# A change to a kernel

A Trainium2 kernel in raw Bass. Each change is traced through the code before it is run; then its result is given, and at the end why.

## The inputs

From the reference program:

~~~python
D_MODEL = 1024
BATCH = 1
SEQ = 512
DEPTH = 2
N_MIXERS = 4
HEAD_DIM = 64
ROPE_THETA = 10000.0
NORM_EPS = 1e-6
PLE_DIM = 256
Q_BLOCK = 128
NEG_INF = -1e30
DIFF_HEADS = D_MODEL // (2 * HEAD_DIM)
DIFF_VDIM = 2 * HEAD_DIM
DIFF_IN = 4 * DIFF_HEADS * HEAD_DIM + DIFF_HEADS * DIFF_VDIM
DIFF_OUT = DIFF_HEADS * DIFF_VDIM
DIFF_LAMBDA_STD = 0.1
NSA_HEADS = D_MODEL // HEAD_DIM
NSA_GROUPS = 4
NSA_CMP_LEN = 32
NSA_CMP_STRIDE = 16
NSA_CMP_HIDDEN = 128
NSA_SLC_BLOCK = 64
NSA_TOPN = 16
NSA_N_LOCAL = 2
NSA_WINDOW = 512
NSA_Q_CHUNK = 16
NSA_FORCE_BONUS = 1e4
NSA_IN = NSA_HEADS * HEAD_DIM + 6 * NSA_GROUPS * HEAD_DIM + 3 * NSA_HEADS
NSA_OUT = NSA_HEADS * HEAD_DIM
MOBA_HEADS = D_MODEL // HEAD_DIM
MOBA_BLOCK = 256
MOBA_TOPK = 3
MOBA_Q_CHUNK = 8
MOBA_IN = 3 * MOBA_HEADS * HEAD_DIM
MOBA_OUT = MOBA_HEADS * HEAD_DIM
DIL_PATTERNS = ((128, 1), (512, 4), (2048, 16))
DIL_HEADS = 8
DIL_Q_BLOCK = 64
DIL_IN = len(DIL_PATTERNS) * 3 * DIL_HEADS * HEAD_DIM
~~~

The reference program's inputs, by name, type and shape:

~~~text
x: float32 [1, 512, 1024]
p: float32 [2, 1, 512, 256]
positions: int32 [1, 512]
norm_gains: float32 [2, 4, 1024]
ple_norm_g: float32 [2, 1024]
ple_gate_w: float32 [2, 1024, 1024]
ple_proj_w: float32 [2, 256, 1024]
ffn_w_up: float32 [2, 1024, 5632]
ffn_conv_w: float32 [2, 3, 5632]
ffn_conv_b: float32 [2, 5632]
ffn_w_down: float32 [2, 2816, 1024]
diff_w_in: float32 [1, 1024, 3072]
diff_w_out: float32 [1, 1024, 1024]
diff_lam_q1: float32 [1, 64]
diff_lam_k1: float32 [1, 64]
diff_lam_q2: float32 [1, 64]
diff_lam_k2: float32 [1, 64]
diff_subln_g: float32 [1, 128]
nsa_w_in: float32 [1, 1024, 2608]
nsa_w_out: float32 [1, 1024, 1024]
nsa_ck_pos: float32 [1, 32, 64]
nsa_ck_w1: float32 [1, 32, 64, 128]
nsa_ck_w2: float32 [1, 128, 64]
nsa_cv_pos: float32 [1, 32, 64]
nsa_cv_w1: float32 [1, 32, 64, 128]
nsa_cv_w2: float32 [1, 128, 64]
moba_w_in: float32 [0, 1024, 3072]
moba_w_out: float32 [0, 1024, 1024]
dil_w_in: float32 [0, 1024, 4608]
dil_w_out: float32 [0, 512, 1024]
~~~

## The kernel

This version passes the check below. Parts that the changes do not touch are left out, as marked.

~~~python
from contextlib import ExitStack, contextmanager
import math
import numpy as np
import concourse.bass as bass
import concourse.mybir as mybir
F32 = mybir.dt.float32
F32R = mybir.dt.float32r
BF16 = mybir.dt.bfloat16
I32 = mybir.dt.int32
ALU = mybir.AluOpType
ACT = mybir.ActivationFunctionType
AX = mybir.AxisListType
P = 128
SEQ = 512
D = 1024
TT = SEQ // P
KT = D // P
HEAD = 64
HALF = D // 2
# ... lines 20 to 25 left out
DIFF_HEADS = D // (2 * HEAD)
LAMBDA_INIT = 0.8 - 0.6 * math.exp(-0.3 * 0)
GROUPS = 4
GHEADS = D // HEAD // GROUPS
CMP_LEN = 32
CMP_STRIDE = 16
N_CMP = (SEQ - CMP_LEN) // CMP_STRIDE + 1
N_PAD = 32
CMP_HIDDEN = 128
FF = 2816
FT = FF // P
PLE = 256
RING = 4
RAW = 2
PLAN, _at = {}, 0
# ... lines 41 to 44 left out
    PLAN[_name] = _at
# ... lines 46 to 56 left out
class Chain:
    def __init__(self, engine, sem):
        self.engine, self.sem, self.base, self.n = engine, sem, 0, 0
    def step(self, ins):
        ins.then_inc(self.sem, 1)
        self.n += 1
    def link(self, ins):
        self.step(ins)
        self.engine.wait_ge(self.sem, self.base + self.n)
    @contextmanager
    def loop(self, start, end, per):
        before = self.base + self.n
        with self.engine.Fori(start, end) as i:
            self.base, self.n = before + per * (i - start), 0
            yield i
            assert self.n == per, (self.n, per)
        self.base, self.n = before + per * (end - start), 0
def trunk(nc, x_in, w_in, const_in, gain_in, conv_in, subln_in, lam_in, pos_in, pT_in, w1_in,
          cpos_in, w2_in, out):
    ctx = ExitStack()
    with ctx:
        def sb(name, shape, dt=F32, on=ctx):
            return on.enter_context(nc.sbuf_tensor(name, shape, dt))
        x = sb("x", [P, TT, D])
        nT_hi = sb("nT_hi", [P, KT, SEQ], F32R)
        nT_lo = sb("nT_lo", [P, KT, SEQ], F32R)
        w_raw = [sb(f"w_raw{i}", [P, D]) for i in range(RAW)]
        w_hi = [sb(f"w_hi{i}", [P, D], F32R) for i in range(RING)]
# ... lines 85 to 88 left out
        g_post = sb("g_post", [P, D])
        xn = sb("xn", [P, D])
# ... lines 91 to 99 left out
        yst = sb("yst", [P, 3, TT])
# ... lines 101 to 104 left out
        y0 = sb("y0", [P, TT, HALF])
# ... lines 106 to 119 left out
        (V, oT0_hi, oT0_lo, qT0, qT1, kT0, kT1, sh, t1, t2, pr, amix, pT, o_raw, o_nrm, o_sq) = overlay(
            ("V", [P, TT, D], F32), ("oT0_hi", [P, KT, SEQ], F32R), ("oT0_lo", [P, KT, SEQ], F32R),
            ("qT0", [P, SEQ], F32), ("qT1", [P, SEQ], F32), ("kT0", [P, SEQ], F32), ("kT1", [P, SEQ], F32),
            ("sh", [P, SEQ], F32), ("t1", [P, SEQ], F32), ("t2", [P, SEQ], F32),
            ("pr", [P, 2, 2, SEQ], F32), ("amix", [P, 2, SEQ], F32), ("pT", [P, 2, SEQ], F32),
            ("o_raw", [P, TT, P], F32), ("o_nrm", [P, TT, P], F32), ("o_sq", [P, TT, P], F32))
# ... lines 126 to 133 left out
        (oT1_hi, oT1_lo, kcmp, Vblk, gates, w1, zb, hid_k, hid_v, cpos, w2, ksh, kt1, kt2, kr) = overlay(
            *keep1, ("w1", [P, CMP_LEN, CMP_HIDDEN], F32), ("zb", [P, GROUPS, N_CMP, CMP_LEN], F32),
            ("hid_k", [P, GROUPS, N_PAD], F32), ("hid_v", [P, GROUPS, N_PAD], F32),
            ("cpos", [P, CMP_LEN], F32), ("w2", [P, 2, HEAD], F32),
            ("ksh", [HEAD, SEQ], F32), ("kt1", [HEAD, SEQ], F32), ("kt2", [HEAD, SEQ], F32),
            ("kr", [HEAD, SEQ], F32))
# ... lines 140 to 151 left out
        banks_a = ctx.enter_context(nc.psum_tensor("banks_a", [P, 4, 512], F32))
        banks_b = ctx.enter_context(nc.psum_tensor("banks_b", [P, 4, 512], F32))
        A, B = [banks_a[:, n, :] for n in range(4)], [banks_b[:, n, :] for n in range(4)]
# ... lines 155 to 171 left out
        S = {n: ctx.enter_context(nc.semaphore(n)) for n in names}
# ... lines 173 to 176 left out
        def _(sp):
            def load(u, slot, turn_):
                sp.dma_start(w_raw[slot][:, :], w_in[u]).then_inc(S[f"w_in{slot}"], 16)
# ... lines 180 to 191 left out
            for t in range(TT):
                sp.wait_ge(S["x_updated"], 4 * (3 * LAYERS - 1) + t + 1)
# ... lines 194 to 196 left out
        def _(pool):
            chain = Chain(pool, S["chain_pool"])
# ... lines 199 to 212 left out
            def o_rinv(h):
# ... lines 214 to 216 left out
                for n in range(NEWTON):
# ... lines 218 to 220 left out
                    last = pool.tensor_tensor(y, y, e, ALU.mult)
                    if n < NEWTON - 1:
                        link(last)
                last.then_inc(S["orinv_done"], 1)
# ... lines 225 to 236 left out
        def _(act):
            chain = Chain(act, S["chain_act"])
            link = chain.link
            def signal(ins, name, value):
                ins.then_inc(S[name], 1)
                act.wait_ge(S[name], value)
            def w_high(u, i=0, per=0):
                if u >= UNITS:
                    return
                if u >= RING:
                    act.wait_ge(S["units_done"], u + 1 - RING + per * i)
                act.wait_ge(S[f"w_in{u % RAW}"], 16 * (u // RAW + 1) + 16 * (per // RAW) * i)
                act.activation(w_hi[u % RING][:, :], w_raw[u % RAW][:, :], ACT.Copy).then_inc(S["w_hi_done"], 1)
            def stats(q, t):
                if q == 0:
                    act.wait_ge(S["x_in"], 16 * TT)
                else:
                    act.wait_ge(S["x_updated"], 4 * (q - 1) + t + 1)
                link(act.activation(junk[:, :], x[:, t, :], ACT.Square, accum_out=ss[:, t:t + 1]))
                signal(act.activation(std[:, t:t + 1], ss[:, t:t + 1], ACT.Sqrt, bias=eps[:, :], scale=1.0 / D),
                       "std_done", 4 * q + t + 1)
            def nT_high(q, t):
                for b in range(2):
                    act.wait_ge(S["xT_done"], 8 * q + 2 * t + b + 1)
                    signal(act.activation(nT_hi[:, 4 * b:4 * b + 4, tok(t)],
                                          B[b][:, :].rearrange("p (k n) -> p k n", k=4), ACT.Copy),
                           "nhi_done", 8 * q + 2 * t + b + 1)
            def gains(q, r):
                if q:
                    act.wait_ge(S["nlo_done"], 8 * q)
                act.dma_start(g_pre[:, :], gain_in[GAINS * (q // 3) + 2 * (q % 3), :, :]).then_inc(S["gain_in"], 16)
# ... lines 268 to 276 stand in the diff
                    link(act.activation(junk[:, 0:HALF], y0[:, t, :], ACT.Square, accum_out=yss[:, 0, t:t + 1]))
                    link(act.activation(yst[:, 0, t:t + 1], yss[:, 0, t:t + 1], ACT.Identity, bias=eps[:, :],
                                        scale=1.0 / D))
                for k in range(n // 2, n - 4):
                    w_high(U + k + RING)
                def y_std(t):
                    if t < TT - 1:
                        act.wait_ge(S["tile_done"], 3 * phase + t + 1)
                    else:
                        act.wait_ge(S["units_done"], U + n)
                    link(act.activation(junk[:, 0:HALF], A[t][:, :], ACT.Square, accum_out=yss[:, 1, t:t + 1]))
                    signal(act.activation(yst[:, 1, t:t + 1], yss[:, 1, t:t + 1], ACT.Sqrt,
                                          bias=yst[:, 0, t:t + 1], scale=1.0 / D), "ystd_done", 4 * r + t + 1)
                y_std(0)
# ... lines 291 to 302 stand in the diff
                def pair(i, p, peeled):
                    j = 2 * i + p
                    slot = (U + 2 * p) % RING
                    del slot
                    if not peeled:
                        act.wait_ge(S["hlo_done"], FT * layer + j - 1)
                    def affine(v, dst, bank):
                        act.wait_ge(S["units_done"], U + 2 * j + v + 1)
                        f = j + v * FT
                        signal(act.activation(dst, bank[:, :], ACT.Identity, bias=conv[:, bass.ds(4 * f + 3, 1)],
                                              scale=conv[:, bass.ds(4 * f + 2, 1)]),
                               "aff_done", 2 * FT * layer + 2 * j + v + 1)
                    affine(0, y0[:, p, :], A[2 * p])
                    w_high(U + RING + 2 * p, i, RING)
                    affine(1, y0[:, 2 + p, :], A[2 * p + 1])
                    act.wait_ge(S["gateconv_done"], FT * layer + j + 1)
                    signal(act.activation(y0[:, p, :], y0[:, p, :], ACT.Gelu_apprx_tanh), "gelu_done",
                           FT * layer + j + 1)
                    w_high(U + RING + 2 * p + 1, i, RING)
                    act.wait_ge(S["h_done"], FT * layer + j + 1)
                    signal(act.activation(hT_hi[:, bass.ds(j, 1), :].rearrange("p a n -> p (a n)"),
                                          y0[:, 2 + p, :], ACT.Copy), "hhi_done", FT * layer + j + 1)
# ... lines 325 to 331 left out
            def embed(layer, q, phase):
                Ua, Up, Ub = (PLAN[f"gate{layer}a"], PLAN[f"ple{layer}"], PLAN[f"gate{layer}b"])
                act.wait_ge(S["units_done"], Ua)
# ... lines 335 to 339 left out
                def sigmoid(half, t, bank):
                    signal(act.activation(sg[:, t, :], bank[t][:, :], ACT.Sigmoid), "sig_done",
# ... lines 342 to 344 left out
                for k in range(2):
                    w_high(Up + k + RING)
                def second(t):
                    if t < TT - 1:
                        act.wait_ge(S["tile_done"], 3 * phase + t + 1)
                    else:
                        act.wait_ge(S["units_done"], Ub + 4)
                    act.wait_ge(S["xhalf_done"], 4 * layer + t + 1)
                    sigmoid(1, t, B)
                if layer == LAYERS - 1:
                    for t in range(TT):
                        second(t)
                    return
                second(0)
                stats(q, 0)
# ... lines 360 to 374 stand in the diff
            gains(0, 0)
            act.dma_start(pos_i[:, :], pos_in).then_inc(S["pos_in"], 16)
            act.dma_start(lam_v[:, :, :], lam_in).then_inc(S["lamv_in"], 16)
            act.dma_start(subg[:, :], subln_in).then_inc(S["sub_in"], 16)
            act.dma_start(conv[:, :], conv_in[0, :, :]).then_inc(S["conv_in"], 16)
            act.wait_ge(S["consts_ready"], 4)
            stats(0, 0)
            w_high(0)
            stats(0, 1)
            w_high(1)
            nT_high(0, 0)
            stats(0, 2)
            w_high(2)
            nT_high(0, 1)
            stats(0, 3)
            w_high(3)
# ... lines 391 to 430 left out
            def head(h, p, first=False, last=False, i=0, per=0, u=0):
# ... lines 432 to 440 left out
                if not last:
                    w_high(u, i, per)
# ... lines 443 to 445 left out
                if not last:
                    w_high(u + 1, i, per)
                p_turned(h, 3)
            UH = PLAN["qk"] + RING
            w_high(UH)
            w_high(UH + 1)
            act.wait_ge(S["lam_ready"], 1)
            head(0, 0, first=True, u=UH + 2)
            with chain.loop(0, (DIFF_HEADS - 2) // 2, 2) as i:
                for p in range(2):
# ... lines 456 to 464 stand in the diff
            gains(3, 2)
            act.dma_start(conv[:, :], conv_in[1, :, :]).then_inc(S["conv_in"], 16)
            embed(0, 3, 2)
            act.dma_start(w1[:, :, :], w1_in).then_inc(S["cmpw_in"], 16)
# ... lines 469 to 471 left out
            for k in range(GROUPS + 1):
                w_high(PLAN["cmp"] + RING + k)
            act.wait_ge(S["units_done"], PLAN["branch"] + 1)
            signal(act.activation(gates[:, :, :], B[2][:, 0:TT * 48].rearrange("p (t n) -> p t n", t=TT), ACT.Sigmoid),
# ... lines 476 to 488 left out
            def goT_high(pair):
                act.wait_ge(S["goT_done"], pair + 1)
                signal(act.activation(oT1_hi[:, bass.ds(pair, 1), :].rearrange("p a n -> p (a n)"),
                                      A[2][:, :], ACT.Copy), "goThi_done", pair + 1)
            def group(g, first, i=0, u=0, per=0):
                def step(h, qt):
                    return 16 * g + 4 * h + qt
                def gexps(h, qt):
                    n = (qt + 1) * P
                    for c in range(2):
                        act.wait_ge(S["gnegmax_done"], step(h, qt) + 1)
                        if not (first and h == 0 and qt < 2):
                            act.wait_ge(S["gT_done"], 2 * step(h, qt) - 2)
# ... lines 502 to 505 left out
                def gp_turned(h, qt):
                    n = (qt + 1) * P
                    act.wait_ge(S["gT_done"], 2 * step(h, qt) + 1)
                    if not (first and h == 0 and qt < 2):
                        act.wait_ge(S["gpv_done"], step(h, qt) - 1)
# ... lines 511 to 552 left out
        def _(dve):
            chain = Chain(dve, S["chain_dve"])
            link = chain.link
            def signal(ins, name, value):
                ins.then_inc(S[name], 1)
                dve.wait_ge(S[name], value)
            def prepare(q, t):
                if t:
                    dve.wait_ge(S["xT_done"], 8 * q + 2 * t)
                else:
                    dve.wait_ge(S["gain_in"], 16 * (q + 1))
                dve.wait_ge(S["std_done"], 4 * q + t + 1)
                link(dve.reciprocal(rinv[:, t:t + 1], std[:, t:t + 1]))
                signal(dve.scalar_tensor_tensor(xn[:, :], x[:, t, :], rinv[:, t:t + 1], g_pre[:, :], ALU.mult,
                                                ALU.mult), "xn_done", 4 * q + t + 1)
            def nT_low(q, t):
                for b in range(2):
                    dve.wait_ge(S["nhi_done"], 8 * q + 2 * t + b + 1)
                    signal(dve.tensor_tensor(nT_lo[:, 4 * b:4 * b + 4, tok(t)],
                                             B[b][:, :].rearrange("p (k n) -> p k n", k=4),
                                             nT_hi[:, 4 * b:4 * b + 4, tok(t)].bitcast(F32), ALU.subtract),
                           "nlo_done", 8 * q + 2 * t + b + 1)
            def output_norm(r, phase, name, n, q):
                U = PLAN[name]
                dve.wait_ge(S["units_done"], U + n // 2)
                for t in range(TT):
                    signal(dve.tensor_copy(y0[:, t, :], B[t][:, :]), "y0_done", 4 * r + t + 1)
                dve.wait_ge(S["gpost_in"], 16 * (r + 1))
                def update(t):
                    if t:
                        dve.wait_ge(S["xT_done"], 8 * q + 2 * t)
                    dve.wait_ge(S["ystd_done"], 4 * r + t + 1)
                    link(dve.reciprocal(yst[:, 2, t:t + 1], yst[:, 1, t:t + 1]))
                    link(dve.scalar_tensor_tensor(xn[:, 0:HALF], y0[:, t, :], yst[:, 2, t:t + 1],
                                                  g_post[:, 0:HALF], ALU.mult, ALU.mult))
                    link(dve.scalar_tensor_tensor(xn[:, HALF:D], A[t][:, :], yst[:, 2, t:t + 1],
                                                  g_post[:, HALF:D], ALU.mult, ALU.mult))
                    signal(dve.tensor_tensor(x[:, t, :], x[:, t, :], xn[:, :], ALU.add), "x_updated",
# ... lines 591 to 601 stand in the diff
                link(dve.stream_shuffle(s_, bank[rows, :], [(n + 16) % 32 for n in range(32)]))
                link(dve.tensor_tensor(b_, s_, sinT[rows, :], ALU.mult))
                signal(dve.tensor_tensor(dst, a_, b_, ALU.add), name, value)
            def mlp(layer, name):
                U = PLAN[name]
                del U
                def pair(i, p):
                    j = 2 * i + p
                    def taps(v, dst, bank):
                        f = j + v * FT
                        dve.wait_ge(S["aff_done"], 2 * FT * layer + 2 * j + v + 1)
                        link(dve.scalar_tensor_tensor(dst[:, 1:SEQ], bank[:, 0:SEQ - 1], conv[:, bass.ds(4 * f + 1, 1)],
                                                      dst[:, 1:SEQ], ALU.mult, ALU.add))
                        last = dve.scalar_tensor_tensor(dst[:, 2:SEQ], bank[:, 0:SEQ - 2], conv[:, bass.ds(4 * f, 1)],
                                                        dst[:, 2:SEQ], ALU.mult, ALU.add)
                        signal(last, ("gateconv_done", "conv_done")[v], FT * layer + j + 1)
                    taps(0, y0[:, p, :], A[2 * p])
                    taps(1, y0[:, 2 + p, :], A[2 * p + 1])
                    dve.wait_ge(S["gelu_done"], FT * layer + j + 1)
                    signal(dve.tensor_tensor(y0[:, 2 + p, :], y0[:, 2 + p, :], y0[:, p, :], ALU.mult), "h_done",
                           FT * layer + j + 1)
                    dve.wait_ge(S["hhi_done"], FT * layer + j + 1)
                    signal(dve.tensor_tensor(hT_lo[:, bass.ds(j, 1), :].rearrange("p a n -> p (a n)"), y0[:, 2 + p, :],
                                             hT_hi[:, bass.ds(j, 1), :].rearrange("p a n -> p (a n)").bitcast(F32),
                                             ALU.subtract), "hlo_done", FT * layer + j + 1)
# ... lines 627 to 630 left out
            def embed(layer, q, phase):
# ... lines 632 to 635 left out
                dve.wait_ge(S["units_done"], Up + 1)
                for t in range(TT):
                    dve.wait_ge(S["sig_done"], 8 * layer + t + 1)
                    link(dve.tensor_tensor(sg[:, t, :], sg[:, t, :], B[t][:, :], ALU.mult))
                    signal(dve.tensor_tensor(x[:, t, 0:HALF], x[:, t, 0:HALF], sg[:, t, :], ALU.add), "xhalf_done",
                           4 * layer + t + 1)
                dve.wait_ge(S["units_done"], Up + 2)
                def second(t):
                    dve.wait_ge(S["sig_done"], 8 * layer + 4 + t + 1)
                    link(dve.tensor_tensor(sg[:, t, :], sg[:, t, :], A[t][:, :], ALU.mult))
                    signal(dve.tensor_tensor(x[:, t, HALF:D], x[:, t, HALF:D], sg[:, t, :], ALU.add), "x_updated",
                           4 * phase + t + 1)
                if layer == LAYERS - 1:
                    for t in range(TT):
                        second(t)
                    return
                second(0)
                prepare(q, 0)
                second(1)
                prepare(q, 1)
                nT_low(q, 0)
                second(2)
                prepare(q, 2)
                nT_low(q, 1)
                second(3)
                prepare(q, 3)
                nT_low(q, 2)
                nT_low(q, 3)
            dve.memset(eps[:, :], EPS).then_inc(S["consts_ready"], 1)
            dve.wait_ge(S["consts_in"], 16)
            dve.tensor_copy(ident[:, :], const[:, C_IDENT:C_IDENT + P]).then_inc(S["consts_ready"], 1)
            dve.tensor_copy(ident_b[:, :], const[:, C_IDENT:C_IDENT + P]).then_inc(S["consts_ready"], 1)
            dve.tensor_copy(causal_b[:, :], const[:, C_CAUSAL:C_CAUSAL + P]).then_inc(S["consts_ready"], 1)
            dve.wait_ge(S["consts_ready"], 4)
            prepare(0, 0)
            prepare(0, 1)
            nT_low(0, 0)
            prepare(0, 2)
            nT_low(0, 1)
            prepare(0, 3)
            nT_low(0, 2)
            nT_low(0, 3)
            dve.wait_ge(S["pos_in"], 16)
            link(dve.tensor_copy(ang[:, :], pos_i[:, :]))
            link(dve.tensor_scalar(ang[:, :], ang[:, :], const[:, C_INV:C_INV + 1], None, ALU.mult))
# ... lines 681 to 701 left out
            for half in range(2):
                dve.wait_ge(S["units_done"], PLAN["v"] + 4 * (half + 1))
# ... lines 704 to 706 left out
            def maxima(h, qt, scores, negmax, step):
                n = (qt + 1) * P
                dve.wait_ge(S[scores], 2 * step + 2)
# ... lines 710 to 745 left out
            def head_rope(h, p, k):
                dve.wait_ge(S["units_done"], PLAN["qk"] + 2 * h + k + 1)
# ... lines 748 to 785 left out
            for g in range(GROUPS):
                dve.wait_ge(S["units_done"], PLAN["cmp"] + g + 1)
# ... lines 788 to 802 left out
            def goT_low(pair):
                dve.wait_ge(S["goThi_done"], pair + 1)
# ... lines 805 to 808 left out
            def group(g, first):
                def step(h, qt):
                    return 16 * g + 4 * h + qt
                U = PLAN["group"]
# ... lines 813 to 817 left out
                def gp_turned(h, qt):
                    n = (qt + 1) * P
                    dve.wait_ge(S["gT_done"], 2 * step(h, qt) + 2)
                    signal(dve.tensor_copy(gpT[:, qt % 2, 1, 0:n], A[3][:, 0:n]), "gpTv_done", step(h, qt) + 1)
                def post(h):
# ... lines 823 to 826 left out
                    dve.wait_ge(S["gpv_done"], step(h, TT - 1) + 1)
                    og4 = og[:, :, :].rearrange("p t (b n) -> p b t n", b=2)
                    for c in range(2):
                        ins = dve.tensor_tensor(og4[:, c, :, :], A[c].rearrange("p (t n) -> p t n", t=TT)[:, :, 0:HEAD],
# ... lines 831 to 837 left out
                for n, dst in enumerate((KK, Qa[0], Qa[1])):
                    dve.wait_ge(S["units_done"], U + 4 * g + (n + 1))
# ... lines 840 to 853 left out
                def blocks():
# ... lines 855 to 857 left out
                    dve.wait_ge(chain.sem, chain.base + chain.n)
                    signal(dve.tensor_reduce(cst[:, 1, :], pc[:, :, :, :].rearrange(flat), AX.X, ALU.add), "cp_done",
                           g + 1)
                def blocks_out():
# ... lines 862 to 868 left out
                    dve.wait_ge(chain.sem, chain.base + chain.n)
# ... lines 870 to 893 left out
            output_norm(2, 3, "out1", 8, 4)
            mlp(1, "up1")
            output_norm(3, 4, "down1", FT, 5)
            embed(1, None, 5)
        @block.tensor
        def _(pe):
            def weights(u, u0=None):
                pe.wait_ge(S["w_lo_done"], u)
            def transpose(dst, src):
                return pe.matmul(dst, src, ident[:, :], start=True, stop=True, is_transpose=True)
            def transposes(q, t):
                pe.wait_ge(S["xn_done"], 4 * q + t + 1)
                if t:
                    pe.wait_ge(S["nlo_done"], 8 * q + 2 * t)
                for b in range(2):
# ... lines 909 to 923 stand in the diff
                    w = (w_hi, w_lo, w_hi)[pas][slot]
                    a = (lhs_hi, lhs_hi, lhs_lo)[pas]
                    m = pe.matmul(bank[:, :], a[:, kk, tok(t)], w[:, c * HALF:(c + 1) * HALF],
                                  start=(kk, pas) == (0, 0), stop=(kk, pas) == (n_k - 1, 2))
                return m
            def by_unit(U, units, banks, lhs_hi, lhs_lo, n_k, before=None):
                for n in units:
# ... lines 931 to 987 stand in the diff
                    for t in range(TT):
                        if half:
                            pe.wait_ge(S["sig_done"], 8 * layer + t + 1)
                        for c in range(2):
                            m = tokens(banks[t], (Up + half) % RING, c, pe_hi, pe_lo, c, t, 2)
# ... lines 993 to 1008 stand in the diff
            pe.wait_ge(S["nlo_done"], 8)
            by_unit(PLAN["v"], range(4), A, nT_hi, nT_lo, KT)
            by_unit(PLAN["v"], range(4, 8), B, nT_hi, nT_lo, KT)
            def project(h, part, p, U0):
                k = part // 3
                if part % 3 == 0:
                    pe.wait_ge(S["w_lo_done"], PLAN["qk"] + 2 * h + k + 1)
                    if not (isinstance(h, int) and h == 0):
                        pe.wait_ge(S["rope_done"], 2 * h + k - 1)
                m = features(A[k], (PLAN["qk"] + 2 * p + k) % RING, nT_hi, nT_lo, part % 3)
                if part % 3 == 2:
                    m.then_inc(S["units_done"], 1)
# ... lines 1021 to 1046 left out
            def turn_o(h):
                pe.wait_ge(S["onrm_done"], h + 1)
                for t in range(TT):
                    m = transpose(A[2][:, tok(t)], o_nrm[:, t, :])
                m.then_inc(S["oT_done"], 1)
            def head(h, p, first=False, last=False):
# ... lines 1053 to 1068 left out
                if not first:
                    turn_o(h - 1)
                    pe.wait_ge(S["oTlo_done"], h)
# ... lines 1072 to 1077 left out
            for part in range(6):
                project(0, part, 0, None)
            pe.wait_ge(S["v_done"], 8)
            head(0, 0, first=True)
            with pe.Fori(0, (DIFF_HEADS - 2) // 2) as i:
# ... lines 1083 to 1099 stand in the diff
            for t in range(TT):
                for k in range(KT):
                    for pas in range(3):
                        w = (w_hi, w_lo, w_hi)[pas][slot]
                        a = (nT_hi, nT_hi, nT_lo)[pas]
                        m = pe.matmul(B[2][:, 48 * t:48 * t + 48], a[:, k, tok(t)], w[:, k * P:k * P + 48],
                                      start=(k, pas) == (0, 0), stop=(k, pas) == (KT - 1, 2))
            m.then_inc(S["units_done"], 1)
            pe.wait_ge(S["cmpw_in"], 48)
            pe.wait_ge(S["zb_done"], 4 * GROUPS)
            for el in range(CMP_LEN):
                for kv in range(2):
                    rows = slice(HEAD * kv, HEAD * kv + HEAD)
                    m = pe.matmul(B[kv][:, 0:GROUPS * N_CMP], w1[rows, el, :], zb[rows, :, :, el],
# ... lines 1114 to 1117 left out
            pe.matmul(B[3][0:HEAD, 0:P], w2[:, 0, :], hid_k[:, :, :].rearrange("p g n -> p (g n)"), start=True,
                      stop=True).then_inc(S["kv_done"], 1)
            for g in range(GROUPS):
                m = pe.matmul(B[3][0:N_PAD, P + HEAD * g:P + HEAD * g + HEAD], hid_v[:, g, :], w2[:, 1, :],
                              start=True, stop=True)
            m.then_inc(S["kv_done"], 1)
            pe.wait_ge(S["kvc_done"], GHEADS)
            def gturn_o(pair):
                pe.wait_ge(S["opair_done"], 2 * pair + 2)
# ... lines 1127 to 1133 stand in the diff
                U = PLAN["group"]
                for n in range(4):
                    weights(4 * g + (U + n + 1))
                    if n < 2 and not first:
                        pe.wait_ge(S["gprobs_done"], 32 * g)
# ... lines 1139 to 1144 stand in the diff
                for t in range(TT):
                    for h in range(GHEADS):
                        q = (Qa, Qx)[h % 2][h // 2]
                        m = pe.matmul(A[1][:, (t * GHEADS + h) * N_PAD:(t * GHEADS + h + 1) * N_PAD],
                                      q[0:HEAD, tok(t)], kcmp[:, bass.ds(g, 1), :].rearrange("p a n -> p (a n)"),
# ... lines 1150 to 1155 left out
                def cturn():
                    pe.wait_ge(S["cp_done"], g + 1)
                    pe.wait_ge(S["gpTv_done"], step(0, 1) + 1)
# ... lines 1159 to 1161 left out
                def cvalues():
                    pe.wait_ge(S["cpTc_done"], g + 1)
                    pe.wait_ge(S["gpTa_done"], step(0, 2) + 1)
                    pe.wait_ge(S["gpTv_done"], step(0, 2) + 1)
# ... lines 1166 to 1169 left out
                def gscores(h, qt):
# ... lines 1171 to 1173 left out
                    else:
                        pe.wait_ge(S["gprobs_done"], 2 * step(h, qt) - 2)
# ... lines 1176 to 1182 left out
                def gturn(h, qt):
                    pe.wait_ge(S["gprobs_done"], 2 * step(h, qt) + 2)
                    if not (first and h == 0 and qt == 0):
                        pe.wait_ge(S["gpTa_done"], step(h, qt))
                        pe.wait_ge(S["gpTv_done"], step(h, qt))
# ... lines 1188 to 1191 left out
                def gvalues(h, qt):
                    pe.wait_ge(S["gpTa_done"], step(h, qt) + 1)
                    pe.wait_ge(S["gpTv_done"], step(h, qt) + 1)
# ... lines 1195 to 1209 left out
                for n, (h, qt) in enumerate(seq):
# ... lines 1211 to 1216 left out
                        cturn()
                        pe.wait_ge(S["cpTc_done"], g + 1)
                    if n == 2:
                        cvalues()
                        pe.wait_ge(S["oc_done"], 2 * g + 2)
# ... lines 1222 to 1233 stand in the diff
def by_features(w):
    k, n = w.shape
    return w.reshape(k // P, P, n // P, P).transpose(2, 1, 0, 3).reshape(n // P, P, D)
def by_tokens(w):
    k = w.shape[0]
    return w.reshape(k // (2 * P), 2, P, 2, HALF).transpose(3, 0, 2, 1, 4).reshape(-1, P, D)
# ... lines 1240 to 1242 left out
def pack(i):
    H = 2 * DIFF_HEADS * HEAD
    dw = i["diff_w_in"][0]
    units = [by_tokens(dw[:, 2 * H:])]
    q, k = by_features(rotary(dw[:, :H])), by_features(rotary(dw[:, H:2 * H]))
    units.append(np.stack([q, k], 1).reshape(-1, P, D))
# ... lines 1249 to 1251 left out
    part = {n: nw[:, at[j]:at[j + 1]] for j, n in enumerate(("kc", "vc", "ks", "vs", "kw", "vw"))}
    for n in ("kc", "ks", "kw"):
        part[n] = rotary(part[n])
    pair = lambda a, b, g: np.concatenate([part[a][:, g * HEAD:(g + 1) * HEAD], part[b][:, g * HEAD:(g + 1) * HEAD]], 1)
    for layer in range(LAYERS):
# ... lines 1257 to 1271 left out
def constants():
# ... lines 1273 to 1280 left out
    last = np.arange(N_PAD) * CMP_STRIDE + CMP_LEN - 1
# ... lines 1282 to 1314 left out
~~~

## The check

Each version is built for the chip and then run in the instruction-level simulator with its race detector on. The run must end, and the outputs must be finite and agree with the reference within bounds. A version can fail by a data race, a semaphore race, a deadlock, NaN or inf, wrong values, a read of memory that it has not written, or a refusal by the build. The simulator fills memory that was never written with NaN and refuses most reads of bytes that still belong to an earlier tile.

## Change 1, to the kernel above

~~~diff
--- before.py
+++ after.py
@@ -268,9 +268,9 @@
                 if r is not None:
                     act.dma_start(g_post[:, :], gain_in[GAINS * (r // 2) + 1 + 2 * (r % 2), :, :])\
                         .then_inc(S["gpost_in"], 16)
-            def output_norm(r, phase, name, n, q):
+            def output_norm(r, phase, name, n, q, asked=0):
                 U = PLAN[name]
-                for k in range(n // 2):
+                for k in range(asked, n // 2):
                     w_high(U + k + RING)
                 for t in range(TT):
                     act.wait_ge(S["y0_done"], 4 * r + t + 1)
@@ -291,12 +291,16 @@
                 stats(q, 0)
                 for t in range(1, TT):
                     y_std(t)
-                    nT_high(q, t - 1)
+                    if t == TT - 1:
+                        nT_high(q, 1)
+                        w_high(U + n + 2)
                     stats(q, t)
-                w_high(U + n)
-                w_high(U + n + 1)
-                nT_high(q, TT - 1)
-                w_high(U + n + 2)
+                    if t == 2:
+                        nT_high(q, 0)
+                        w_high(U + n)
+                        w_high(U + n + 1)
+                nT_high(q, 2)
+                nT_high(q, 3)
                 w_high(U + n + 3)
             def mlp(layer, name):
                 U = PLAN[name]
@@ -360,15 +364,15 @@
                 second(1)
                 stats(q, 1)
                 second(2)
+                stats(q, 2)
                 nT_high(q, 0)
-                stats(q, 2)
+                w_high(Ub + 4)
+                w_high(Ub + 5)
                 second(3)
                 nT_high(q, 1)
+                w_high(Ub + 6)
                 stats(q, 3)
-                w_high(Ub + 4)
-                w_high(Ub + 5)
                 nT_high(q, 2)
-                w_high(Ub + 6)
                 nT_high(q, 3)
                 w_high(Ub + 7)
             act.dma_start(const[:, :], const_in).then_inc(S["consts_in"], 16)
@@ -456,9 +460,10 @@
                     head(2 * i + (p + 1), (p + 1) % 2, i=i, per=4, u=UH + 4 + 2 * p)
             head(DIFF_HEADS - 1, 1, last=True)
             o_out(DIFF_HEADS - 1)
+            w_high(PLAN["out0"] + RING)
             oT_high(DIFF_HEADS - 1)
             gains(1, None)
-            output_norm(0, 0, "out0", 8, 1)
+            output_norm(0, 0, "out0", 8, 1, asked=1)
             gains(2, 1)
             mlp(0, "up0")
             output_norm(1, 1, "down0", FT, 2)
@@ -591,11 +596,14 @@
                            4 * phase + t + 1)
                 update(0)
                 prepare(q, 0)
-                for t in range(1, TT):
+                update(1)
+                prepare(q, 1)
+                for t in range(2, TT):
                     update(t)
-                    nT_low(q, t - 1)
+                    nT_low(q, t - 2)
                     prepare(q, t)
-                nT_low(q, TT - 1)
+                nT_low(q, 2)
+                nT_low(q, 3)
             def rope(bank, dst, name, value, rows=slice(0, P), tmp=None):
                 s_, a_, b_ = tmp
                 chain.step(dve.tensor_tensor(a_, bank[rows, :], cosT[rows, :], ALU.mult))
@@ -909,15 +917,15 @@
                     for k in range(4):
                         m = transpose(B[b][:, k * P:(k + 1) * P], xn[:, (4 * b + k) * P:(4 * b + k + 1) * P])
                     m.then_inc(S["xT_done"], 1)
-            def features(bank, slot, rhs_hi, rhs_lo, part=None, n_k=KT):
-                steps = [(k, pas) for k in range(n_k) for pas in range(3)]
+            def features(bank, slot, rhs_hi, rhs_lo, part=None, cols=slice(0, SEQ)):
+                steps = [(k, pas) for k in range(KT) for pas in range(3)]
                 if part is not None:
                     steps = steps[8 * part:8 * part + 8]
                 for k, pas in steps:
                     w = (w_hi, w_hi, w_lo)[pas][slot]
                     r = (rhs_hi, rhs_lo, rhs_hi)[pas]
-                    m = pe.matmul(bank[:, :], w[:, k * P:(k + 1) * P], r[:, k, :], start=(k, pas) == (0, 0),
-                                  stop=(k, pas) == (n_k - 1, 2))
+                    m = pe.matmul(bank[:, cols], w[:, k * P:(k + 1) * P], r[:, k, cols], start=(k, pas) == (0, 0),
+                                  stop=(k, pas) == (KT - 1, 2))
                 return m
             def tokens(bank, slot, c, lhs_hi, lhs_lo, kk, t, n_k):
                 for pas in range(3):
@@ -931,57 +939,71 @@
                     weights(U + n + 1)
                     if before:
                         before(n)
-                    for c in range(2):
-                        kk = 2 * n + c - (n_k if 2 * n >= n_k else 0)
-                        for t in range(TT):
-                            m = tokens(banks[t], (U + n) % RING, c, lhs_hi, lhs_lo, kk, t, n_k)
-                    m.then_inc(S["units_done"], 1)
-            def by_tile(U, units, banks, lhs_hi, lhs_lo, n_k, between, free=None):
+                    of_tiles(U, n, range(TT), banks, lhs_hi, lhs_lo, n_k).then_inc(S["units_done"], 1)
+            def of_tiles(U, n, tiles, banks, lhs_hi, lhs_lo, n_k):
+                for c in range(2):
+                    kk = 2 * n + c - (n_k if 2 * n >= n_k else 0)
+                    for t in tiles:
+                        m = tokens(banks[t], (U + n) % RING, c, lhs_hi, lhs_lo, kk, t, n_k)
+                return m
+            def by_tile(U, units, banks, lhs_hi, lhs_lo, n_k, within, free=None):
                 weights(U + units[-1] + 1)
                 for t in range(TT):
                     if free:
                         free(t)
                     for n in units:
-                        for c in range(2):
-                            kk = 2 * n + c - (n_k if 2 * n >= n_k else 0)
-                            m = tokens(banks[t], (U + n) % RING, c, lhs_hi, lhs_lo, kk, t, n_k)
+                        if n == units[2]:
+                            within(t)
+                        m = of_tiles(U, n, (t,), banks, lhs_hi, lhs_lo, n_k)
                         if t == TT - 1:
                             m.then_inc(S["units_done"], 1)
                     if t < TT - 1:
                         m.then_inc(S["tile_done"], 1)
-                    between(t)
+            def cross(U, q, part):
+                pe.wait_ge(S["nlo_done"], 8 * q + 4)
+                weights(U + 1)
+                part(0, 0)
+                transposes(q, 2)
+                weights(U + 2)
+                part(1, 0)
+                transposes(q, 3)
+                weights(U + 3)
+                part(2, 0)
+                pe.wait_ge(S["nlo_done"], 8 * q + 8)
+                for n in range(3):
+                    part(n, 1).then_inc(S["units_done"], 1)
+            def feature_part(U):
+                return lambda n, m: features(A[n], (U + n) % RING, nT_hi, nT_lo, cols=slice(256 * m, 256 * m + 256))
+            def feature_start(U, q):
+                cross(U, q, feature_part(U))
+                weights(U + 4)
+                features(A[3], (U + 3) % RING, nT_hi, nT_lo).then_inc(S["units_done"], 1)
             def output(U, n, q, lhs_hi, lhs_lo, n_k, r, before=None):
                 by_unit(U, range(n // 2), B, lhs_hi, lhs_lo, n_k, before)
                 by_unit(U, range(n // 2, n - 4), A, lhs_hi, lhs_lo, n_k)
-                def between(t):
-                    if t == 1:
-                        pe.wait_ge(S["y0_done"], 4 * r + 4)
-                    if t:
-                        transposes(q, t - 1)
-                by_tile(U, range(n - 4, n), A, lhs_hi, lhs_lo, n_k, between)
-                transposes(q, TT - 1)
+                def within(t):
+                    if t >= 2:
+                        if t == 2:
+                            pe.wait_ge(S["y0_done"], 4 * r + 4)
+                        transposes(q, t - 2)
+                by_tile(U, range(n - 4, n), A, lhs_hi, lhs_lo, n_k, within)
             def mlp(layer, name, q):
                 U = PLAN[name]
-                pe.wait_ge(S["nlo_done"], 8 * q + 8)
-                def pair(i, p, peeled):
-                    if not peeled:
-                        pe.wait_ge(S["conv_done"], FT * layer + 2 * i + (p - 1))
-                    for v in range(2):
-                        weights(U + (2 * p + v + 1) + 4 * i)
-                        features(A[2 * p + v], (U + 2 * p + v) % RING, nT_hi, nT_lo).then_inc(S["units_done"], 1)
-                for p in range(2):
-                    pair(0, p, True)
+                feature_start(U, q)
                 with pe.Fori(1, FT // 2) as i:
                     for p in range(2):
-                        pair(i, p, False)
+                        pe.wait_ge(S["conv_done"], FT * layer + 2 * i + (p - 1))
+                        for v in range(2):
+                            weights(U + (2 * p + v + 1) + 4 * i)
+                            features(A[2 * p + v], (U + 2 * p + v) % RING, nT_hi, nT_lo).then_inc(S["units_done"], 1)
             def down(layer, name, q, r):
                 def hidden(n):
                     pe.wait_ge(S["hlo_done"], FT * layer + min(2 * n + 2, FT))
                 output(PLAN[name], FT, q, hT_hi, hT_lo, FT, r, hidden)
             def embed(layer, q, after_q):
                 Ua, Up, Ub = PLAN[f"gate{layer}a"], PLAN[f"ple{layer}"], PLAN[f"gate{layer}b"]
-                pe.wait_ge(S["nlo_done"], 8 * after_q + 8)
-                by_unit(Ua, range(4), A, nT_hi, nT_lo, KT)
+                cross(Ua, after_q, lambda n, m: of_tiles(Ua, n, (2 * m, 2 * m + 1), A, nT_hi, nT_lo, KT))
+                by_unit(Ua, (3,), A, nT_hi, nT_lo, KT)
                 pe.wait_ge(S["pelo_done"], layer + 1)
                 for half, banks in enumerate((B, A)):
                     weights(Up + half + 1)
@@ -993,16 +1015,12 @@
                     m.then_inc(S["units_done"], 1)
                 def free(t):
                     pe.wait_ge(S["xhalf_done"], 4 * layer + t + 1)
-                def between(t):
-                    if q is None:
-                        return
-                    if t == 2:
-                        pe.wait_ge(S["sig_done"], 8 * layer + 6)
-                        transposes(q, 0)
-                    if t == 3:
-                        for n in range(1, TT):
-                            transposes(q, n)
-                by_tile(Ub - 4, range(4, 8), B, nT_hi, nT_lo, KT, between, free)
+                def within(t):
+                    if q is not None and t >= 2:
+                        if t == 2:
+                            pe.wait_ge(S["sig_done"], 8 * layer + 6)
+                        transposes(q, t - 2)
+                by_tile(Ub - 4, range(4, 8), B, nT_hi, nT_lo, KT, within, free)
             pe.wait_ge(S["consts_ready"], 4)
             for t in range(TT):
                 transposes(0, t)
@@ -1083,17 +1101,16 @@
                 for p in range(2):
                     head(2 * i + (p + 1), (p + 1) % 2)
             head(DIFF_HEADS - 1, 1, last=True)
-            turn_o(DIFF_HEADS - 1)
-            pe.wait_ge(S["oTlo_done"], DIFF_HEADS)
-            output(PLAN["out0"], 8, 1, oT0_hi, oT0_lo, KT, 0)
+            def last_head(n):
+                if n == 2:
+                    turn_o(DIFF_HEADS - 1)
+                if n == 3:
+                    pe.wait_ge(S["oTlo_done"], DIFF_HEADS)
+            output(PLAN["out0"], 8, 1, oT0_hi, oT0_lo, KT, 0, last_head)
             mlp(0, "up0", 1)
             down(0, "down0", 2, 1)
             embed(0, 3, 2)
-            pe.wait_ge(S["nlo_done"], 8 * 3 + 8)
-            U = PLAN["cmp"]
-            for g in range(GROUPS):
-                weights(U + g + 1)
-                features(A[g], (U + g) % RING, nT_hi, nT_lo).then_inc(S["units_done"], 1)
+            feature_start(PLAN["cmp"], 3)
             U = PLAN["branch"]
             weights(U + 1)
             slot = U % RING
@@ -1127,7 +1144,6 @@
                 for t in range(TT):
                     m = transpose(A[2][:, tok(t)], opair[:, t, :])
                 m.then_inc(S["goT_done"], 1)
-                pe.wait_ge(S["goTlo_done"], pair + 1)
             def group(g, first):
                 def step(h, qt):
                     return 16 * g + 4 * h + qt
@@ -1139,6 +1155,7 @@
                     features(B[n], (U + n) % RING, nT_hi, nT_lo).then_inc(S["units_done"], 1)
                     if n == 1 and not first:
                         gturn_o(2 * g - 1)
+                        pe.wait_ge(S["goTlo_done"], 2 * g)
                 pe.wait_ge(S["gqx_done"], 2 * g + 2)
                 if not first:
                     pe.wait_ge(S["oread_done"], 8 * g)
@@ -1222,12 +1239,17 @@
                     if (h, qt) == (2, 2):
                         pe.wait_ge(S["gpTa_done"], step(2, 2) + 1)
                         gturn_o(2 * g)
+                        pe.wait_ge(S["goTlo_done"], 2 * g + 1)
                 gvalues(*seq[-1])
             group(0, True)
             with pe.Fori(1, GROUPS) as g:
                 group(g, False)
-            gturn_o(2 * GROUPS - 1)
-            output(PLAN["out1"], 8, 4, oT1_hi, oT1_lo, KT, 2)
+            def last_pair(n):
+                if n == 1:
+                    gturn_o(2 * GROUPS - 1)
+                if n == 3:
+                    pe.wait_ge(S["goTlo_done"], 2 * GROUPS)
+            output(PLAN["out1"], 8, 4, oT1_hi, oT1_lo, KT, 2, last_pair)
             mlp(1, "up1", 4)
             down(1, "down1", 5, 3)
             embed(1, None, 5)
~~~

### Trace

1. The hunks, in the diff's order.
 - ACT `output_norm`: new `asked`; `nT_high(q, 0)` moves after `stats(q, 2)`, `nT_high(q, 1)` after `y_std(3)`, and the `w_high` calls move earlier.
 - ACT `embed`: `stats(q, 2)` now stands before `nT_high(q, 0)`; `w_high(Ub + 4..6)` move.
 - ACT top level: `w_high(PLAN["out0"] + RING)` goes before `oT_high(7)`, with `asked=1`.
 - DVE `output_norm`: `update(1)`, `prepare(q, 1)` are peeled; `nT_low(q, t - 2)` follows `update(t)`.
 - PE `features`: gains `cols`, loses `n_k`.
 - PE: `of_tiles`, `within` inside `by_tile`, `cross`, `feature_part`, `feature_start`; `output`, `mlp` and `embed` use them. Banks A, B; semaphores nlo_done, xT_done, units_done, tile_done.
 - PE `embed`: `within` replaces `between`.
 - PE top level: `last_head` places `turn_o(7)` at n == 2; `feature_start(PLAN["cmp"], 3)`.
 - PE group: the `goTlo_done` wait leaves `gturn_o` and goes to its callers; `last_pair` for out1.

2. `w_high(out0 + 4)` before `oT_high(7)`. Its wait is units_done >= out0 + 4 + 1 - 4 = out0 + 1, which is PE's unit 0. Does unit 0 need `oT_high(7)`? With n_k = 8, unit n covers kk = 2n and 2n + 1, so units 0, 1, 2 read kk 0 to 5 and unit 3 reads kk 6 and 7. The hook places `turn_o(7)` before unit 2 and `pe.wait_ge(S["oTlo_done"], DIFF_HEADS)` before unit 3. Unit 0 needs neither, so no cycle arises here. `asked=1` then gives out0 + 5, +6, +7, and no unit is requested twice.

3. Unit 0 of out0 now writes B[0..3] before any wait on `onrm_done`. Does something of head 7 still read a B bank, such as the value output behind `o_raw`? The bank of the value matmul and the lines that evacuate it are left out, so this stays undecided.

4. PE output, `by_tile` with units 4..7 for out0, q = 1, r = 0. Tiles 0 and 1 run with no transposes, and tile_done rises to 1 and 2. In tile 2, `within(2)` runs before unit 6: it waits y0_done >= 4, then `transposes(1, 0)`. In tile 3, `within(3)` runs `transposes(1, 1)` before unit 6, after units 4 and 5 have been signalled.

5. ACT in the same phase. `y_std(0)` and `y_std(1)` need tile_done 1 and 2, which PE gives without help. `y_std(2)` needs tile_done 3, at the end of PE's tile 2. The later `w_high(U + n)` needs units_done U + 5 and `w_high(U + n + 1)` needs U + 6: units 4 and 5 in tile 3, both before `within(3)`. These two waits alone close without a cycle.

6. DVE in the same phase, traced with numbers. xT_done stands at 8 after q = 0, nlo_done at 8, x_updated at 0.
 - `update(0)`: ystd_done 1; x_updated becomes 1. `prepare(1, 0)`: std_done 5; xn_done becomes 5.
 - PE `transposes(1, 0)`: `pe.wait_ge(S["xn_done"], 4 * q + t + 1)` = 5 passes; t is 0, so no nlo_done wait; xT_done becomes 10.
 - `update(1)`: `dve.wait_ge(S["xT_done"], 8 * q + 2 * t)` = 10 passes; x_updated becomes 2. `prepare(1, 1)`: xT_done 10 and std_done 6; xn_done becomes 6.
 - Loop t = 2: `update(2)` first waits xT_done >= 8 + 4 = 12. The two increments from 10 to 12 can come only from `transposes(1, 1)`.

7. Can `transposes(1, 1)` run then? Its lines are unchanged: `if t:` and `pe.wait_ge(S["nlo_done"], 8 * q + 2 * t)`, which is nlo_done >= 10. nlo_done is raised by `nT_low`; 9 and 10 come from `nT_low(1, 0)`. In the new DVE order that call is `nT_low(q, t - 2)` with t = 2, behind `update(2)` in the same stream. `update(2)` waits xT_done 12. So DVE waits for PE, and PE for an instruction behind DVE's wait. DVE's wait is the first thing in `update(2)`, so no reordering frees it: the stream of an engine passes its waits in program order.

8. Could the cycle be escaped by another increment of xT_done or nlo_done? xT_done is raised in `transposes`, twice a call; the next call in PE's stream is the blocked one. nlo_done's printed increment is in `nT_low`. Under the old order `nT_low(q, 0)` stood before `prepare(q, 1)` and before `update(2)`, and so nlo_done reached 10 before xT_done 12 was asked for. The escape does not exist.

9. The ACT side of the same phase. After `y_std(2)`, `stats(1, 2)` waits `x_updated >= 4 * (q - 1) + t + 1` = 3, given by DVE's `update(2)`. `nT_high(1, 0)` stands after it, and `nT_low(1, 0)` needs its nhi_done 9. So a second cycle exists: `update(2)` waits for `transposes(1, 1)`, that for nlo_done 10, that for nhi_done, and that for `update(2)`. Moving only one engine's lines back would not have freed the phase: with DVE's alone this cycle stays, with ACT's alone that of steps 6 to 8.

10. Embed, q = 3, phase 2. ACT: `second(2)`, then `stats(3, 2)` waiting x_updated >= 4·2 + 3 = 11, then `nT_high(3, 0)`. The DVE lines are untouched: `prepare(q, 1)`, `nT_low(q, 0)`, `second(2)`. `nT_low(3, 0)` needs nhi_done 25 from `nT_high(3, 0)`; x_updated 11 comes from DVE's `second(2)`, after `nT_low(3, 0)`. This is another cycle of ACT and DVE, met later than the one of step 7.

11. Remaining hunks. `cross` does the column halves: tokens 0 to 255 need nlo_done 8q + 4, while `transposes(q, 2)` and `(q, 3)` stand between the parts. By feature, each bank's half 0 starts with `start=True` on columns 0 to 255 and half 1 later starts again on columns 256 to 511 of the same bank. The Trainium skill's page on PSUM says that a `first_mm` matmul clears the written-bits of the whole bank but no data; half 0's sum is already complete when half 1 starts, since `part(n, 0)` runs all 24 steps. Its data stays. That closes.

12. The gturn waits: n == 1 in group waits `goTlo_done, 2 * g` for pair 2g - 1, and (2, 2) waits 2g + 1 for pair 2g; both equal the old pair + 1. `last_pair` places `gturn_o(7)` before unit 1 and the goTlo_done wait of 8 before unit 3, which reads kk 6 and 7. These counts close.

13. Weighing. The cycle of steps 6 to 8 lies in the first `output_norm`, holds on every schedule, and rests wholly on printed lines; the cycles of steps 9 and 10 back it up. The open matter of step 3 would show earlier as a race if a B bank of head 7 were still being read, but the lines that would show it are left out. The forecast is that the run stops in out0 with DVE waiting at xT_done 12 and PE at nlo_done 10.

Verdict before the run: it deadlocks (chance of passing: 3 in 100).

### Result

The version deadlocked.

~~~text
DeadlockException: Deadlock detected!
simulate(): machine quiescent with 44 timeline(s) still parked — deadlock:
  core 0 I-10132: parked on SemWait { wait: SyncWait { sync_type: semaphore, id: 111, ant_name: Some("w_lo_done"), wait_mode: sem_ge_reg, wait_value: None, wait_reg: Some("SP_tmp_65") }, receive_overhead_ns: 0 }
  core 0 I-320: parked on SemWait { wait: SyncWait { sync_type: semaphore, id: 110, ant_name: Some("w_hi_done"), wait_mode: sem_ge_reg, wait_value: None, wait_reg: Some("Pool_tmp_317") }, receive_overhead_ns: 35 }
  core 0 I-3358: parked on SemWait { wait: SyncWait { sync_type: semaphore, id: 124, ant_name: Some("xT_done"), wait_mode: sem_ge_imm, wait_value: Some(12), wait_reg: None }, receive_overhead_ns: 11 }
  core 0 I-6016: parked on SemWait { wait: SyncWait { sync_type: semaphore, id: 126, ant_name: Some("nlo_done"), wait_mode: sem_ge_imm, wait_value: Some(10), wait_reg: None }, receive_overhead_ns: 29 }
[cut]
~~~

## Trying a fix

Steps 6 to 9 found this: I-3358, parked at `xT_done` 12, is DVE's `update(2)`; I-6016, at `nlo_done` 10, is PE's `transposes(1, 1)`. The same slip stands before `update(3)`; step 10's cycle in `embed` needs mending too. The message is cut.

~~~diff
--- before.py
+++ after.py
@@ -295,7 +295,8 @@
                         nT_high(q, 1)
                         w_high(U + n + 2)
+                    if t == 2:
+                        nT_high(q, 0)
                     stats(q, t)
                     if t == 2:
-                        nT_high(q, 0)
                         w_high(U + n)
                         w_high(U + n + 1)
@@ -600,6 +601,6 @@
                 prepare(q, 1)
                 for t in range(2, TT):
+                    nT_low(q, t - 2)
                     update(t)
-                    nT_low(q, t - 2)
                     prepare(q, t)
                 nT_low(q, 2)
@@ -662,6 +663,6 @@
                 second(1)
                 prepare(q, 1)
+                second(2)
                 nT_low(q, 0)
-                second(2)
                 prepare(q, 2)
                 nT_low(q, 1)
~~~

In `output_norm`, `nT_high(q, 0)` and `nT_low(q, 0)` now precede the waits of tile 2, and `nT_low(q, 1)` lets `cross` reach `transposes(q, 2)` before `update(3)` needs it. In `embed`, `second(2)` does not touch `xn`, so it can free `stats(q, 2)` first. All counts stay. The remaining risk is a hidden race, likely over head 7's B banks or in left-out lines. Chance of passing: 84 in 100.

The patched version passed the check.

The run confirms that the three hunks together pass the check; no run tested one alone, and the patched version was not run on a chip. The patch cures the fault. It gives up part of the planned delay: `nT_high(q, 0)` stands before `stats(q, 2)` again (not before every wait of tile 2, since `y_std(2)` still waits ahead of it), and `nT_low(q, t - 2)` before `update(t)`. `cross` and `within` stay, and in `embed` ACT keeps the changed order.

## Why change 1 failed

The rule comes from the code and the message: an engine's stream cannot pass a wait that only a later instruction of that stream can lead to meeting. Before the change, `nT_low(q, t - 1)` stood ahead of `update(t + 1)` on DVE, and `nT_high(q, t - 1)` ahead of `stats(q, t)` on ACT. The Trainium skill's page on hangs lists an unsatisfiable set of semaphore waits as a cause, so a chip would hang too (not run).

The trace in hindsight. The verdict before the run was right. Steps 6 to 8 decided it, and their two waits are the ones the message prints.

The cycles of steps 9 and 10 hold by the printed code.

The failing run stopped before step 10's cycle. In the patched version DVE's `second(2)` stands before `nT_low(q, 0)`, so x_updated 11 no longer depends on nhi_done 25.

Step 3 rested on left-out lines. The patch touches none of those lines, and its run raised no race, which speaks against the doubt in the simulator only. The PE lines read in steps 11 and 12 are untouched as well and passed with it.

To carry over. When waits or increments are reordered on an engine, as when a software pipeline across engines is deepened by one tile, list for each wait that was moved, or that an increment was moved behind, which instruction raises its semaphore. Follow that chain, through the waits ahead of each such instruction, until it either ends before the wait or returns to the same engine behind it. Waits left unchanged, such as the nlo_done wait in `transposes`, still fix the old depth.
